# A change to a kernel

A Trainium2 kernel in raw Bass. Each change is traced through the code before it is run; then its result is given, and at the end why.

## The inputs

From the reference program:

~~~python
D_MODEL = 1024
BATCH = 1
SEQ = 2048
DEPTH = 1
DEC_BATCH = 8
DEC_SEQ = 4
PAST_LEN = 2048
PAGE_SIZE = 128
W_GROUP = D_MODEL // 4
D_MIX = 4 * W_GROUP
N_HEADS = 4
HEAD_DIM = W_GROUP // N_HEADS
N_IN_COLS = 9 * W_GROUP
CONV_A = 4
CONV_B = 3
RGLRU_C = 8.0
POOL_WINDOWS = (2, 4, 8, 16)
POOL_BUF = max(POOL_WINDOWS) - 1
POOL_GROUP = W_GROUP // len(POOL_WINDOWS)
D_FF = 4 * D_MODEL
Q_BLOCK = 128
SB_BIAS_INIT = -7.0
ALPHA = (2.0 * DEPTH) ** 0.25
BETA = (8.0 * DEPTH) ** -0.25
LN_EPS = 1e-5
kernel_name = "hybrid_parallel_heads_decode_step"
~~~

The reference program's inputs, by name, type and shape:

~~~text
x_prompt: float32 [1, 2048, 1024]
x_sample: float32 [8, 4, 1024]
cache_k: float32 [1, 160, 128, 4, 64]
cache_v: float32 [1, 160, 128, 4, 64]
state_rglru_h: float32 [1, 8, 256]
state_conv_a: float32 [1, 8, 3, 256]
state_conv_b: float32 [1, 8, 2, 256]
state_pool: float32 [1, 8, 15, 256]
page_table: int32 [8, 16]
ln_in_g: float32 [1024]
ln_in_b: float32 [1024]
w_in: float32 [1, 1024, 2304]
conv_a_w: float32 [1, 4, 256]
conv_a_b: float32 [1, 256]
lru_wa: float32 [1, 4, 64, 64]
lru_ba: float32 [1, 256]
lru_wx: float32 [1, 4, 64, 64]
lru_bx: float32 [1, 256]
lru_lambda: float32 [1, 256]
conv_b_w: float32 [1, 3, 256]
sb_bias: float32 [1, 4]
pool_w: float32 [1, 4, 64, 64]
pool_scale: float32 [1, 256]
w_out: float32 [1, 1024, 1024]
ln1_g: float32 [1, 1024]
ln1_b: float32 [1, 1024]
w_ff1: float32 [1, 1024, 4096]
w_ff2: float32 [1, 4096, 1024]
ln2_g: float32 [1, 1024]
ln2_b: float32 [1, 1024]
~~~

## The kernel

This version passes the check below. Parts that the changes do not touch are left out, as marked.

~~~python
from contextlib import ExitStack, contextmanager
import numpy as np
import concourse.bass as bass
from concourse import mybir
F32 = mybir.dt.float32
F32R = mybir.dt.float32r
I32 = mybir.dt.int32
ACT = mybir.ActivationFunctionType
ALU = mybir.AluOpType
P = 128
D = 1024
KT = D // P
SEQ = 2048
DECB, DECT = 8, 4
SMP = DECB * DECT
TOK = SEQ + SMP
BLK = 416
NB = TOK // BLK
ROW = 104
NR = BLK // ROW
NC_IN = 18
FT = 32
HF = FT // 2
NN = 8
# ... lines 25 to 35 left out
HD = 64
# ... lines 37 to 46 left out
EPS = 1e-5
RC = 8.0
BUFA, BUFB, BUFP = 3, 2, 15
WINDOWS = (2, 4, 8, 16)
FAR = -1e30
XA, GA, XB, GB, GC, Q, K, V, XP = range(9)
ORDER = [(g, c) for g in (XA, GA, XB, GC, GB, XP, K, V, Q) for c in (0, 1)]
AT = {gc: n for n, gc in enumerate(ORDER)}
K0 = AT[K, 0]
# ... lines 56 to 63 stand in the diff
    return tile[:, a:a + DECB * (halo + DECT)].rearrange("p (b t) -> p b t", b=DECB)
def new_of(tile):
    return tile[:, SEQ:TOK].rearrange("p (b t) -> p b t", b=DECB)
def tile_of(t, k):
    return t[:, bass.ds(k, 1), :].rearrange("p o t -> p (o t)")
# ... lines 69 to 103 left out
SLOTS = N_UNITS + 4
SHARE = (50, 50, SLOTS - ALONE - 100)
SLOT_AT = {}
for _b, _n in enumerate(SHARE):
    for _j in range(_n):
# ... lines 109 to 114 stand in the diff
    return v, i, CHW if a < c else (i + 1) * P, a == c
def build(nc, x_all, w_all, pvec, lnp, rows2, gates_a, gates_x, poolw, sbh, sbr, masks, ident_d, ck, cv, ptab,
          st_h, st_a, st_b, st_p, y_out, kv_out, so_out):
    ctx = ExitStack()
    with ctx:
        def sb(name, shape, dt=F32, stack=ctx):
            return stack.enter_context(nc.sbuf_tensor(name, shape, dt))
        def sem(name):
            return ctx.enter_context(nc.semaphore(name))
        proj_d = nc.dram_tensor("proj_scratch", (NC_IN, P, TOK), F32, kind="Internal").ap()
        x1_d = nc.dram_tensor("x1_scratch", (KT, P, TOK), F32, kind="Internal").ap()
        y_d = nc.dram_tensor("mixed_scratch", (KT, P, TOK), F32, kind="Internal").ap()
# ... lines 127 to 129 left out
        PS = ctx.enter_context(nc.psum_tensor("PS", [P, 8, 512], F32))
        ident = sb("ident", [P, P])
        raw = sb("w_raw", [P, 2, KT * P])
        wh = sb("w_hi", [P, 2, KT * P], F32R)
        wl = sb("w_lo", [P, 2, KT * P], F32R)
        pv = sb("pv", [P, 2, NPV])
        ln_gb = sb("ln_gb", [P, 4, KT])
# ... lines 137 to 140 left out
        bn = sb("bn", [P, 4, 2, 6])
        mv = sb("mv", [P, 4, 2])
        var = sb("var", [P, 4])
        std = sb("std", [P, 4])
        rstd = sb("rstd", [P, 4])
        nmr = sb("nmr", [P, 4])
        gsel = sb("gsel", [P, 2, 3, P])
        lam = sb("lam", [P, 2, 8])
        so = sb("so", [P, 2, SO_N])
        ptb = sb("ptb", [1, DECB * NPG], I32)
        tri = sb("tri", [P, P])
# ... lines 152 to 165 stand in the diff
            MW = SEQ + BUFP + DECB * (BUFP + DECT)
            mx = [sb(f"mx{n}", [P, MW], F32, e2) for n in range(8)]
            qbd = sb("qbd", [P, 2368], F32, e2)
            kqs = sb("kqs", [P, 6, SMP], F32, e2)
            kpg = sb("kpg", [P, RING, 4, 2 * P], F32, e2)
# ... lines 171 to 175 left out
        with ExitStack() as e:
            whc = sb("w_hi_c", [P, KT * P], F32R, e)
            wlc = sb("w_lo_c", [P, KT * P], F32R, e)
            ah = sb("a_hi", [P, KT, BLK], F32R, e)
            al = sb("a_lo", [P, KT, BLK], F32R, e)
            hh = sb("h_hi", [P, KT, BLK], F32R, e)
            hl = sb("h_lo", [P, KT, BLK], F32R, e)
            acc = sb("mlp_sum", [P, KT, BLK], F32, e)
            xr = sb("x_residual", [P, KT, BLK], F32, e)
# ... lines 185 to 209 left out
                    ycs = sb("ycs", [P, 2, SMP], F32, e4)
        def w_hi(n):
            return wh[:, n % 3, :] if n % 3 < 2 else whc[:, :]
        def w_lo(n):
            return wl[:, n % 3, :] if n % 3 < 2 else wlc[:, :]
# ... lines 215 to 227 stand in the diff
        s_xc, s_gps, s_gev = sem("xc_made"), sem("gate_product_done"), sem("gate_evacuated")
        s_mxa, s_mxv = sem("mix_act_made"), sem("mix_dve_made")
        s_mst = [sem("ya_stored"), sem("yb_stored"), sem("yd_stored")]
        s_lam = sem("lambda_step")
        s_mfree = sem("mix_tiles_free")
# ... lines 233 to 257 left out
        s_xfa, s_xfd = sem("x_full_even_made"), sem("x_full_odd_made")
# ... lines 259 to 261 left out
        def wait_apart(eng, sem, value):
            eng.wait_ge(sem, value)
            eng.nop(nofuse=True)
        class Tally:
            def __init__(self, eng, sem):
                self.eng, self.sem, self.base, self.n = eng, sem, 0, 0
            def up(self, ins):
                ins.then_inc(self.sem, 1)
                self.n += 1
            def sync(self):
                wait_apart(self.eng, self.sem, self.base + self.n)
# ... lines 273 to 276 left out
            def loop(self, count, per):
                base, n = self.base, self.n
                with self.eng.Fori(0, count) as i:
                    self.base, self.n = base + n + i * per, 0
                    yield i
                    assert self.n == per, (self.n, per)
                self.base, self.n = base, n + count * per
        block = ctx.enter_context(nc.Block())
        @block.sync
        def _(sp):
            n_const = [0]
# ... lines 288 to 328 stand in the diff
                    sp.dma_start(kqs[:, 2 * n + c, :], src[t + c, :, SEQ:TOK]).then_inc(s_kqs, 16)
            sp.wait_ge(s_pt, 16)
            with sp.Fori(0, NPG // 4) as c:
                for b in range(DECB):
                    ids = [sp.value_load(ptb[0:1, bass.ds(c * 4 + (b * NPG + g), 1)], min_val=0, max_val=ck.shape[0] - 1)
                           for g in range(4)]
                    sp.wait_ge(s_ktr, c * DECB + (b + 1))
                    for g in range(4):
                        sp.dma_start(kpg[:, b % RING, g, :], ck[bass.ds(ids[g], 1)].rearrange("o p n -> p (o n)")).then_inc(
# ... lines 338 to 344 left out
            def load_weights(n):
                sp.wait_ge(s_wl, n + (NC_IN - 1))
                sp.dma_start(raw[:, n % 2, :], w_all[tile_at(n)]).then_inc(s_raw[n % 2], 16)
# ... lines 348 to 367 left out
            def load_v(v):
# ... lines 369 to 371 left out
                sp.dma_start(vst[:, :], kv_out[2 + h // 2, HD * (h % 2):HD * (h % 2) + HD, a * CHW:(a + 1) * CHW]).then_inc(s_vin2, 16)
# ... lines 373 to 384 left out
            def cols(b):
                return slice(b * BLK, (b + 1) * BLK)
            def load_x1(b):
                if b:
                    sp.wait_ge(s_fev, (b - 1) * FT + KT)
                sp.dma_start(xr[:, :, :], x1_d[:, :, cols(b)].rearrange("k p t -> p k t")).then_inc(s_x1in, 16)
            def load_y(b):
                if b:
                    sp.wait_ge(s_bt, NB * KT + b * KT)
                if b > 1:
                    sp.wait_ge(s_out, 16 * NR * (b - 1))
                for k in (0, 6):
                    w = 4 if k == 0 else 2
                    sp.dma_start(yin[:, k:k + w, :], y_d[k:k + w, :, cols(b)].rearrange("k p t -> p k t")).then_inc(s_yin, 16)
            def load_y_attention(b):
# ... lines 400 to 402 left out
                sp.dma_start(yin[:, 4:6, :], y_d[4:6, :, cols(b)].rearrange("k p t -> p k t")).then_inc(s_yin2, 16)
            def store_row(b, j):
                sp.wait_ge(s_row, b * NR + j + 1)
                sp.dma_start(y_out[b * BLK + j * ROW:b * BLK + (j + 1) * ROW], nat3[0:ROW, j, :]).then_inc(s_out, 16)
# ... lines 407 to 410 left out
            def sample_pages(m):
# ... lines 412 to 416 left out
                for g, page in enumerate(ids):
                    sp.dma_start(vpg[:, c, g, :], cv[bass.ds(page, 1)].rearrange("o p n -> p (o n)")).then_inc(s_vin[c], 16)
# ... lines 419 to 434 left out
            for n in range(N_STEPS):
# ... lines 436 to 451 left out
                if b == 3:
# ... lines 453 to 456 left out
                    if r == 44:
                        sp.wait_ge(s_yse, 4)
                        for c in range(2):
                            sp.dma_start(y_d[4 + c, :, SEQ:TOK], ycs[:, c, :]).then_inc(s_yst, 16)
            for j in range(NR):
                store_row(NB - 1, j)
# ... lines 463 to 500 stand in the diff
                pe.wait_ge(s_xc, 2 * c + (1 if what < 2 else 2))
                src = mx[2] if what < 2 else mx[5]
                for a in range(0, TOK, CHW):
                    w = min(CHW, TOK - a)
                    if mixed >= 2:
                        pe.wait_ge(s_gev, mixed - 1)
                    pe.matmul(PS[:, 6 + mixed % 2, 0:w], gsel[:, c, what, :], src[:, a:a + w], start=True, stop=True).then_inc(s_gps, 1)
# ... lines 508 to 510 left out
            def keys(c):
                for b in range(DECB + 1):
                    if b < DECB:
                        pe.wait_ge(s_kin[b % RING], c * (64 * DECB // RING) + 64 * (b // RING + 1))
                        pe.wait_ge(s_kte, c * DECB + (b + 1))
                        for h in range(2):
                            for g in range(4):
                                ins = pe.transpose(PS[:, 2 * (b % 2) + h, g * P:(g + 1) * P],
                                                   kpg[:, b % RING, g, h * P:(h + 1) * P], ident[:, :])
# ... lines 520 to 530 left out
            for c in range(2):
                pe.transpose(PS[0:SMP, 6 + c, 0:P], kqs[:, 4 + c, :], ident[:, :]).then_inc(s_vnt, 1)
            pe.wait_ge(s_qbd, 4)
            pe.sem_inc(s_ktr, RING)
            pe.sem_inc(s_kmm, 2)
            pe.sem_inc(s_sns, 1)
# ... lines 537 to 558 left out
            pe.transpose(PS[0:DECT, 5, 0:P], sS[:, PAST:PAST + DECT], ident[:, :]).then_inc(s_wtr, 1)
# ... lines 560 to 593 left out
            def weigh(v):
# ... lines 595 to 599 left out
                for j in range(4):
                    first = j * P if a == c else 0
# ... lines 602 to 644 left out
            def dense(n):
                kind, b, q, i = step_at(n)
                pe.wait_ge(s_wl, n + (NC_IN + 1))
# ... lines 648 to 652 left out
                for g, k in enumerate(order):
                    if i == 0:
                        if kind == "down":
                            pe.wait_ge(s_hl, b * FT + q * KT + k + 1)
                        elif kind == "up" and q == 0:
                            pe.wait_ge(s_xl, (NB + b) * KT + k + 1)
                        elif kind == "out" and g % 2 == 0:
                            pe.wait_ge(s_yl, b * 4 + g // 2 + 1)
                    w_h, w_l = w_hi(n)[:, k * P:(k + 1) * P], w_lo(n)[:, k * P:(k + 1) * P]
                    pe.matmul(out, w_h, mh_[:, k, :], start=(g == 0), stop=False)
                    pe.matmul(out, w_h, ml_[:, k, :], start=False, stop=False)
                    ins = pe.matmul(out, w_l, mh_[:, k, :], start=False, stop=(g == KT - 1))
# ... lines 665 to 667 left out
            def forward(src, e, j, lnb):
                for k in range(KT):
                    bank = 4 + 2 * (j % 2) + k // 4
                    ins = pe.transpose(PS[0:ROW, bank, (k % 4) * P:(k % 4 + 1) * P], src[:, k, j * ROW:(j + 1) * ROW], ident[:, :])
                ins.then_inc(s_ft, 1)
            def norm1_row(b, j):
                if j == 0:
                    pe.wait_ge(s_oev, (b + 1) * KT)
                if j >= 2:
                    pe.wait_ge(s_nat, NATB + b * NR + j - 1)
                forward(xr, 0, j, 0)
            def norm1_back(b, ks):
                for k in ks:
# ... lines 681 to 687 stand in the diff
                    ins.then_inc(s_bt, 1)
            def norm2_row(b, j):
                if j == 0:
                    pe.wait_ge(s_fev, (b + 1) * FT)
                if j >= 2:
                    pe.wait_ge(s_row, b * NR + j - 1)
# ... lines 694 to 696 left out
            for n in range(N_STEPS):
                b, r = divmod(n - KT, STEPS_B)
                if n == KT:
                    attention_paused(ALONE)
                    for j in range(NR):
                        norm1_row(0, j)
                    norm1_back(0, range(KT))
                if b >= 0:
# ... lines 705 to 715 left out
                    if b >= 1 and r == 8:
                        pe.wait_ge(s_row, b * NR)
                    if b == 3 and 8 <= r < 40:
                        sample_values(r - 8)
                if n in SLOT_AT:
                    attention(SLOT_AT[n])
                dense(n)
            for j in range(NR):
                norm2_row(NB - 1, j)
# ... lines 725 to 762 stand in the diff
                    w = min(CHW, TOK - a)
                    act.wait_ge(s_gps, n + 1)
                    act.activation(dst[:, a:a + w], PS[:, 6 + n % 2, 0:w], func, bias=bias, scale=scale).then_inc(s_gev, 1)
                    n += 1
                return n
            act.wait_ge(s_vnt, 2)
            for c in range(2):
                act.activation(vnat[:, c * P:(c + 1) * P], PS[0:SMP, 6 + c, 0:P], ACT.Copy).then_inc(s_vnat, 1)
            act.sem_inc(s_kte, 2)
            n = 0
            act.wait_ge(s_const, CONST_ALL)
            act.wait_ge(s_lam, 1)
            own.up(act.activation(lam[:, :, 1], lam[:, :, 0], ACT.Exp, scale=-1.0))
# ... lines 776 to 789 left out
            def pooled(c):
# ... lines 791 to 794 left out
                act.sem_inc(s_mxa, 1)
            def new_scores():
                act.wait_ge(s_zn, 1)
                act.activation(sS[:, PAST:PAST + DECT], PS[:, 5, 0:DECT], ACT.Sigmoid, bias=bias_h[:, NH:NH + 1], scale=HD ** -0.5)
                act.activation(nS[:, PAST:PAST + DECT], PS[:, 5, 0:DECT], ACT.Sigmoid, bias=nbias_h[:, NH:NH + 1],
                               scale=-HD ** -0.5).then_inc(s_sns, 1)
            def keys(c):
                for b in range(DECB):
                    act.wait_ge(s_ktr, c * DECB + (b + RING + 1))
                    act.wait_ge(s_kmm, c * DECB + (b + 1))
                    act.activation(kts[:, b % 2, :, :], PS[:, 2 * (b % 2):2 * (b % 2) + 2, :], ACT.Copy).then_inc(s_kte, 1)
# ... lines 806 to 808 left out
                act.activation(nS[:, own_c], PS[:, 4, :], ACT.Sigmoid, bias=nbias_h[:, NH:NH + 1], scale=-HD ** -0.5).then_inc(s_sns, 1)
# ... lines 810 to 817 left out
            for g in range(4):
                act.wait_ge(s_wtr, g + 1)
                act.activation(wtS[:, 4 * g:4 * g + 4, :].rearrange("p a b -> p (a b)"), PS[:, g, :], ACT.Copy).then_inc(s_wte, 1)
            act.wait_ge(s_wtr, 5)
            act.activation(wtN[:, :], PS[0:DECT, 5, 0:P], ACT.Copy).then_inc(s_wte, 1)
            pooled(1)
            def round_q(w):
# ... lines 825 to 827 left out
                act.activation(qs[:, w % 2, :], qst[:, :], ACT.Copy).then_inc(s_qhi, 1)
            def round_k(v):
# ... lines 830 to 832 left out
                act.activation(khl[:, v % 2, 0, :], kst[:, :], ACT.Copy).then_inc(s_khi, 1)
            def round_v(v):
# ... lines 835 to 837 left out
                act.activation(vhl[:, :, 0:HD], PS[:, 4, 0:4 * HD].rearrange("p (j d) -> p j d", d=HD), ACT.Copy).then_inc(s_vhi, 1)
            def sigmoids(t):
# ... lines 840 to 848 left out
                act.activation(nP[:, t % 6, 0:w], PS[:, 6, 0:w], ACT.Sigmoid, scale=-HD ** -0.5, bias=nbias_h[:, h:h + 1]).then_inc(s_sn, 1)
            def round_w(t):
# ... lines 851 to 855 left out
                act.activation(wth[:, 0:nj, i * P:(i + 1) * P], PS[:, 5 + 2 * (t % 2), 0:w].rearrange("p (j q) -> p j q", q=P),
                               ACT.Copy).then_inc(s_wth, 1)
            def low_part(w):
# ... lines 859 to 861 left out
                act.activation(ytm[:, :], PS[HD:P, 3, :], ACT.Copy).then_inc(s_ylow, 1)
# ... lines 863 to 875 left out
            def hi_ahead(n):
# ... lines 877 to 880 left out
                act.wait_ge(s_raw[n % 2], 16 * (NC_IN // 2 + 1 + n // 2))
                act.activation(w_hi(n), raw[:, n % 2, :], ACT.Copy).then_inc(s_wh, 1)
            def hidden(n):
# ... lines 884 to 888 left out
                act.activation(hf[:, f % 2, :], PS[:, n % 3, 0:BLK], ACT.Relu).then_inc(s_r, 1)
# ... lines 890 to 892 left out
                act.activation(hh[:, i, :], hf[:, f % 2, :], ACT.Copy).then_inc(s_hh, 1)
            def split_y(b, g):
# ... lines 895 to 901 left out
                act.activation(ah[:, k:k + 2, :], yin[:, k:k + 2, :], ACT.Copy).then_inc(s_yh, 1)
            def row_std(e):
                j = e % NR
                act.wait_ge(s_ve, NB + e + 1)
                act.activation(std[0:ROW, j:j + 1], var[0:ROW, j:j + 1], ACT.Sqrt).then_inc(s_std, 1)
            def row_norm(e, n1):
                j = e % NR
                act.wait_ge(s_nmr, NB + n1 + 1)
                bank = 4 + 2 * (j % 2)
                if j == 0:
                    act.wait_ge(s_yl, (n1 // NR + 1) * 4)
                norm(PS[0:ROW, bank:bank + 2, :].rearrange("p a b -> p (a b)"), nat3[0:ROW, j, :], j, j)
            def norm1_rows(b, js):
                e = NR * max(0, 2 * b - 1)
                for j in js:
                    row_std(e + j)
                for j in js:
                    row_norm(e + j, b * NR + j)
            def norm1_back(b, ks):
                for k in ks:
                    if k % 2 == 0:
# ... lines 923 to 931 stand in the diff
            round_q(0)
            round_k(0)
            for tau in range(ALONE):
                attention(tau)
            for g in range(4):
# ... lines 937 to 959 left out
                        norm1_back(b, (6, 7))
                    if b >= 1 and r in (1, 3, 5, 7):
                        norm2_std(b - 1, r // 2)
            for j in range(NR):
                norm2_std(NB - 1, j)
# ... lines 965 to 1020 stand in the diff
            def conv(dst, src, c, col, taps, halo, bias):
                ext = ext_of(src, halo)
                dst_s = dst[:, SEQ:TOK].rearrange("p (b t) -> p b t", b=DECB)
                for j in range(taps):
                    for d_, s_ in ((dst[:, 0:SEQ], src[:, j:j + SEQ]), (dst_s, ext[:, :, j:j + DECT])):
                        if j == 0:
                            own.up(dve.tensor_scalar(d_, s_, pv[:, c, col:col + 1], bias, ALU.mult, ALU.add))
                        else:
                            own.up(dve.scalar_tensor_tensor(out=d_, in0=s_, scalar=pv[:, c, col + j:col + j + 1], in1=d_,
                                                            op0=ALU.mult, op1=ALU.add))
                    own.sync()
            dve.wait_ge(s_const, CONST_ALL)
            op(dve.tensor_scalar(nbias_h[:, :], bias_h[:, :], -1.0, None, ALU.mult))
            L = lambda n: lam[:, :, n]
            lamv = pv[:, :, PLAM]
            op(dve.tensor_scalar(L(4), lamv, -1.0, None, ALU.mult))
            dve.tensor_tensor(L(0), lamv, L(4), ALU.max).then_inc(s_lam, 1)
            dve.wait_ge(s_act, 1)
            dve.tensor_scalar(L(2), L(1), 1.0, None, ALU.add).then_inc(s_lam, 1)
# ... lines 1040 to 1049 left out
            dve.tensor_scalar(L(7), L(5), RC / 2, None, ALU.mult).then_inc(s_lam, 1)
            op(dve.memset(qbd[:, :], 0.0))
            dve.wait_ge(s_kqs, 96)
            for h in range(NH):
                rows = slice(HD * (h % 2), HD * (h % 2) + HD)
                a = (h // 2) * P + h * DECT
                dst = qbd[rows, a:a + DECB * 272].rearrange("p (b s) -> p b s", s=272)[:, :, 0:DECT]
                dve.tensor_copy(dst, kqs[rows, h // 2, :].rearrange("p (b t) -> p b t", b=DECB)).then_inc(s_qbd, 1)
            def sample_weights():
# ... lines 1059 to 1066 left out
                dve.tensor_tensor(sS[:, :], sS[:, :], pS[:, 1:W + 1], ALU.mult).then_inc(s_ws, 1)
            for c in range(2):
# ... lines 1069 to 1071 left out
                dve.sem_inc(s_xc, 1)
# ... lines 1073 to 1093 left out
                dve.tensor_tensor(T(6), T(6), T(1), ALU.mult).then_inc(s_mxv, 1)
                dve.wait_ge(s_mxv, 2 * c + 1)
                dve.sem_inc(s_mfree, 1)
# ... lines 1097 to 1107 left out
                dve.tensor_tensor(T(4), T(4), T(2), ALU.mult).then_inc(s_mxv, 1)
                dve.wait_ge(s_mxv, 2 * c + 2)
                dve.sem_inc(s_mfree, 1)
# ... lines 1111 to 1143 left out
                dve.sem_inc(s_xc, 1)
                dve.sem_inc(s_mfree, 1)
            def round_q(w):
                dve.wait_ge(s_qhi, w + 1)
                dve.tensor_tensor(qs[HD:P, w % 2, :], qst[HD:P, :], qs[HD:P, w % 2, :].bitcast(F32), ALU.subtract).then_inc(s_qlo, 1)
            def round_k(v):
                dve.wait_ge(s_khi, v + 1)
                dve.tensor_tensor(khl[:, v % 2, 1, :], kst[:, :], khl[:, v % 2, 0, :].bitcast(F32), ALU.subtract).then_inc(s_klo, 1)
            def round_v(v):
                dve.wait_ge(s_vhi, v + 1)
                dve.tensor_tensor(vhl[:, :, HD:P], PS[:, 4, 0:4 * HD].rearrange("p (j d) -> p j d", d=HD), vhl[:, :, 0:HD].bitcast(F32),
                                  ALU.subtract).then_inc(s_vlo, 1)
# ... lines 1156 to 1162 left out
            def mult(t):
# ... lines 1164 to 1190 left out
            def lo_ahead(n):
                if n >= N_STEPS:
                    return
                dve.wait_ge(s_wh, n + (NC_IN + 1))
                dve.tensor_tensor(w_lo(n), raw[:, n % 2, :], w_hi(n).bitcast(F32), ALU.subtract).then_inc(s_wl, 1)
            def result(n):
# ... lines 1197 to 1199 left out
                if kind == "out":
                    if o == 0:
                        dve.wait_ge(s_x1in, 16 * (b + 1))
                    dve.scalar_tensor_tensor(out=xr[:, o, :], in0=xr[:, o, :], scalar=ALPHA, in1=ps, op0=ALU.mult,
                                             op1=ALU.add).then_inc(s_oev, 1)
                elif q == 0:
                    if o == 0 and b:
                        dve.wait_ge(s_ft, NR * (2 * b + 1))
                    dve.scalar_tensor_tensor(out=acc[:, o, :], in0=xr[:, o, :], scalar=ALPHA, in1=ps, op0=ALU.mult,
                                             op1=ALU.add).then_inc(s_fev, 1)
                else:
                    dve.tensor_tensor(acc[:, o, :], acc[:, o, :], ps, ALU.add).then_inc(s_fev, 1)
            def hidden_lo(n):
# ... lines 1213 to 1215 left out
                dve.tensor_tensor(hl[:, i, :], hf[:, f % 2, :], hh[:, i, :].bitcast(F32), ALU.subtract).then_inc(s_hl, 1)
            def split_y(b, g):
                k = KORD[2 * g]
                dve.wait_ge(s_yh, b * 4 + g + 1)
                dve.tensor_tensor(al[:, k:k + 2, :], yin[:, k:k + 2, :], ah[:, k:k + 2, :].bitcast(F32), ALU.subtract).then_inc(s_yl, 1)
            def row_var(e):
# ... lines 1222 to 1228 left out
                dve.tensor_scalar(var[0:ROW, j:j + 1], mv[0:ROW, j, 1:2], EPS, None, ALU.add).then_inc(s_ve, 1)
            def row_rstd(e):
                j = e % NR
                dve.wait_ge(s_std, NB + e + 1)
                op(dve.reciprocal(rstd[0:ROW, j:j + 1], std[0:ROW, j:j + 1]))
            def norm1_rows(b, js):
# ... lines 1235 to 1237 left out
                for j in js:
                    row_rstd(e + j)
                    dve.scalar_tensor_tensor(out=nmr[0:ROW, j:j + 1], in0=mv[0:ROW, j, 0:1], scalar=-1.0,
                                             in1=rstd[0:ROW, j:j + 1], op0=ALU.mult, op1=ALU.mult).then_inc(s_nmr, 1)
            def norm1_back(b, ks):
                for k in ks:
                    if k % 2:
                        dve.wait_ge(s_bt, (NB + b) * KT + k + 1)
                        dve.tensor_scalar(xr[:, k, :], PS[:, 4 + k % 4, 0:BLK], ln_gb[:, 2, k:k + 1], ln_gb[:, 3, k:k + 1],
                                          ALU.mult, ALU.add).then_inc(s_xfd, 1)
                for k in ks:
                    dve.wait_ge(s_xh, (NB + b) * KT + k + 1)
                    dve.tensor_tensor(al[:, k, :], xr[:, k, :], ah[:, k, :].bitcast(F32), ALU.subtract).then_inc(s_xl, 1)
            def norm2_row(b, j):
# ... lines 1252 to 1260 left out
                dve.scalar_tensor_tensor(out=row, in0=row, scalar=rstd[0:ROW, j:j + 1], in1=gb2[0:ROW, 1, :], op0=ALU.mult,
                                         op1=ALU.add).then_inc(s_row, 1)
            def sample_result():
                dve.wait_ge(s_vnuse, DECB)
                for h in range(NH):
                    rows = slice(HD * (h % 2), HD * (h % 2) + HD)
                    src = PS[rows, 3, 64 * (h // 2):64 * (h // 2) + DECB * 8].rearrange("p (b s) -> p b s", s=8)
                    src = src[:, :, DECT * (h % 2):DECT * (h % 2) + DECT]
                    dve.tensor_copy(ycs[rows, h // 2, :].rearrange("p (b t) -> p b t", b=DECB), src).then_inc(s_yse, 1)
# ... lines 1270 to 1309 left out
            for j in range(NR):
                norm2_row(NB - 1, j)
        @block.gpsimd
        def _(pool):
            own = Tally(pool, s_pool)
# ... lines 1315 to 1322 stand in the diff
                for dst, t in ((mx[0][:, BUFA:BUFA + SEQ], XA), (mx[1][:, 0:SEQ], GA)):
                    pool.dma_start(dst, proj_d[AT[t, c], :, 0:SEQ]).then_inc(s_mld[0], 16)
                pool.dma_start(ext_of(mx[0], BUFA)[:, :, BUFA:], new_of(proj_d[AT[XA, c]])).then_inc(s_mld[0], 16)
                pool.dma_start(ext_of(mx[0], BUFA)[:, :, 0:BUFA], st_a[c]).then_inc(s_mld[0], 16)
                pool.dma_start(mx[1][:, SEQ:TOK], proj_d[AT[GA, c], :, SEQ:TOK]).then_inc(s_mld[0], 16)
                pool.dma_start(hs[:, c, :], st_h[c]).then_inc(s_mld[0], 16)
                pool.wait_ge(s_mxv, 2 * c + 1)
                pool.dma_start(y_d[0 + c], mx[6][:, 0:TOK]).then_inc(s_mst[0], 16)
                pool.wait_ge(s_mfree, 3 * c + 1)
                pool.dma_start(mx[0][:, 0:TOK], proj_d[AT[XB, c]]).then_inc(s_mld[1], 16)
                pool.dma_start(mx[1][:, 0:TOK], proj_d[AT[GC, c]]).then_inc(s_mld[1], 16)
                pool.dma_start(mx[2][:, 0:TOK], proj_d[AT[GB, c]]).then_inc(s_mld[1], 16)
                pool.dma_start(ext_of(mx[3], BUFB)[:, :, 0:BUFB], st_b[c]).then_inc(s_mld[1], 16)
                pool.wait_ge(s_mxv, 2 * c + 2)
                pool.dma_start(y_d[2 + c], mx[4][:, 0:TOK]).then_inc(s_mst[1], 16)
                pool.wait_ge(s_mfree, 3 * c + 2)
                pool.dma_start(mx[0][:, BUFP:BUFP + SEQ], proj_d[AT[XP, c], :, 0:SEQ]).then_inc(s_mld[2], 16)
                pool.dma_start(ext_of(mx[0], BUFP)[:, :, BUFP:], new_of(proj_d[AT[XP, c]])).then_inc(s_mld[2], 16)
                pool.dma_start(ext_of(mx[0], BUFP)[:, :, 0:BUFP], st_p[c]).then_inc(s_mld[2], 16)
                pool.wait_ge(s_mxa, c + 1)
                pool.dma_start(y_d[6 + c], mx[6][:, 0:TOK]).then_inc(s_mst[2], 16)
# ... lines 1344 to 1361 left out
def kernel(**inputs):
# ... lines 1363 to 1370 left out
    w_all = np.concatenate([w_in, w_o, w_1[:NN]] + iteration)
# ... lines 1372 to 1418 left out
~~~

## The check

Each version is built for the chip and then run in the instruction-level simulator with its race detector on. The run must end, and the outputs must be finite and agree with the reference within bounds. A version can fail by a data race, a semaphore race, a deadlock, NaN or inf, wrong values, a read of memory that it has not written, or a refusal by the build. The simulator fills memory that was never written with NaN and refuses most reads of bytes that still belong to an earlier tile.

## Change 1, to the kernel above

~~~diff
--- before.py
+++ after.py
@@ -56,8 +56,8 @@
 PCW, PCB, PBA, PBX, PLAM, PBW, PSC, PINV, NPV = 0, 4, 5, 6, 7, 8, 11, 12, 13
 SO_H, SO_A, SO_B, SO_P = 0, 1 + DECB, 1 + DECB + BUFA * (1 + DECB), 1 + DECB + (BUFA + BUFB) * (1 + DECB)
 SO_N = (1 + DECB) * (1 + BUFA + BUFB + BUFP)
-NAT0 = NR
-NATB = NAT0 + NR * NB
+NATB = NR * NB
+XFB = NB * KT // 2
 CONST_ALL = 16 * 18
 def ext_of(tile, halo):
     a = SEQ + halo
@@ -109,6 +109,15 @@
         SLOT_AT[base_of(_b) + 8 + _j] = ALONE + sum(SHARE[:_b]) + _j
 KORD = (0, 1, 2, 3, 6, 7, 4, 5)
 NEED = (4, 8, 12, 16, 16)
+GRP = 4
+P_STEPS = [(p, b) for b in range(NB) for p in range(GRP)] + [(p, b) for p in range(GRP, NC_IN) for b in range(NB)]
+N_P = len(P_STEPS)
+STG = 4
+STORES = [16 * len(range(u, N_P, STG)) for u in range(STG)]
+def p_slot(p):
+    return (p + 2) % 4
+def last_p_step(p):
+    return max(j for j, (q, b) in enumerate(P_STEPS) if q == p)
 def unit(t):
     v, i = divmod(t, 4)
     c, h, a = SETS[v]
@@ -152,14 +161,28 @@
         above = sb("above_diagonal", [P, P], F32R)
         ident_r = sb("ident_r", [P, P], F32R)
         with ExitStack() as e1:
-            xh = sb("x_hi", [P, KT, TOK], F32R, e1)
-            xl = sb("x_lo", [P, KT, TOK], F32R, e1)
+            whp = sb("w_hi_p", [P, 2, KT * P], F32R, e1)
+            wlp = sb("w_lo_p", [P, 2, KT * P], F32R, e1)
+            xha = sb("x_hi", [P, NB - 1, KT, BLK], F32R, e1)
+            xla = sb("x_lo", [P, NB - 1, KT, BLK], F32R, e1)
+            rows_a = sb("rows_a", [P, NR, D], F32, e1)
+            xf = sb("x_full", [P, 4, BLK], F32, e1)
+            stage = sb("stage", [P, STG, BLK], F32, e1)
             with ExitStack() as e:
-                xin = sb("xin", [P, NR, D], F32, e)
-                nat1 = sb("nat1", [P, NR, D], F32, e)
-                t1 = sb("t1", [P, KT, BLK], F32, e)
+                xhb = sb("x_hi_last", [P, KT, BLK], F32R, e)
+                xlb = sb("x_lo_last", [P, KT, BLK], F32R, e)
             with ExitStack() as e:
-                stage = sb("stage", [P, 2, TOK], F32, e)
+                rows_b = sb("rows_b", [P, NR, D], F32, e)
+        def x_hi(b):
+            return xha[:, b, :, :] if b < NB - 1 else xhb[:, :, :]
+        def x_lo(b):
+            return xla[:, b, :, :] if b < NB - 1 else xlb[:, :, :]
+        def x_rows(b):
+            return rows_b if b % 2 else rows_a
+        def wp_hi(p):
+            return wh[:, p_slot(p), :] if p_slot(p) < 2 else whp[:, p_slot(p) - 2, :]
+        def wp_lo(p):
+            return wl[:, p_slot(p), :] if p_slot(p) < 2 else wlp[:, p_slot(p) - 2, :]
         with ExitStack() as e2:
             wtS = sb("wtS", [P, NPG, P], F32, e2)
             wtN = sb("wtN", [DECT, P], F32, e2)
@@ -215,13 +238,13 @@
         s_const = sem("const_in")
         s_raw = [sem("raw_in0"), sem("raw_in1")]
         s_wh, s_wl = sem("w_hi_made"), sem("w_lo_made")
-        s_xin, s_t1st = sem("xin_in"), sem("x1_stored")
+        s_xin, s_t1st = [sem("xin_in_a"), sem("xin_in_b")], sem("x1_stored")
         s_ve, s_std, s_nmr = sem("var_made"), sem("std_made"), sem("nmr_made")
         s_nat = sem("tile_normalised")
         s_bt = sem("back_transposed")
-        s_xh, s_xf, s_xl = sem("x_hi_made"), sem("x_full_made"), sem("x_lo_made")
-        s_grp, s_ev1 = sem("proj_group_done"), sem("proj_evacuated")
-        s_stg = [sem("stage_stored0"), sem("stage_stored1")]
+        s_xh, s_xl = sem("x_hi_made"), sem("x_lo_made")
+        s_pst, s_ev1 = sem("proj_step_done"), sem("proj_evacuated")
+        s_stg = [sem(f"stage_stored{n}") for n in range(STG)]
         s_act, s_dve, s_pool = sem("act_own"), sem("dve_own"), sem("pool_own")
         s_mld = [sem("mix_loaded_a"), sem("mix_loaded_b"), sem("mix_loaded_d")]
         s_mzero = sem("mix_halo_zeroed")
@@ -288,41 +311,67 @@
             def const(dst, src):
                 sp.dma_start(dst, src).then_inc(s_const, 16)
                 n_const[0] += 16
-            def load_raw(slot, tile):
-                sp.dma_start(raw[:, slot, :], w_all[bass.ds(tile, 1)].rearrange("o p n -> p (o n)")).then_inc(
-                    s_raw[slot], 16)
-            sp.sem_inc(s_nat, NAT0)
+            def load_raw(p):
+                if p >= 2:
+                    sp.wait_ge(s_wl, p - 1)
+                sp.dma_start(raw[:, p % 2, :], w_all[p]).then_inc(s_raw[p % 2], 16)
+            def load_rows(b):
+                if b >= 2:
+                    sp.wait_ge(s_bt, (b - 1) * KT)
+                for j in range(NR):
+                    at = b * BLK + j * ROW
+                    sp.dma_start(x_rows(b)[0:ROW, j, :], x_all[at:at + ROW]).then_inc(s_xin[b % 2], 16)
+            def store_x1(b, k):
+                sp.wait_ge(s_xfa, b * 4 + k // 2 + 1)
+                sp.wait_ge(s_xfd, b * 4 + k // 2 + 1)
+                sp.dma_start(x1_d[k:k + 2, :, b * BLK:(b + 1) * BLK].rearrange("k p t -> p k t"), xf[:, k % 4:k % 4 + 2, :]).then_inc(s_t1st, 16)
+            def store_stage(j):
+                p, b = P_STEPS[j]
+                dst = kv_out[p - K0] if K0 <= p < K0 + 4 else proj_d[p]
+                sp.wait_ge(s_ev1, j + 1)
+                sp.dma_start(dst[:, b * BLK:(b + 1) * BLK], stage[:, j % STG, :]).then_inc(s_stg[j % STG], 16)
             const(ident[:, :], ident_d)
             const(ln_gb[:, :, :], lnp)
-            load_raw(0, 0)
-            load_raw(1, 1)
-            with sp.Fori(0, NB) as b:
-                sp.wait_ge(s_nat, b * NR + NAT0)
-                sp.dma_start(xin[0:ROW], x_all[bass.ds(b * BLK, BLK)].rearrange("(j p) d -> p j d", p=ROW)).then_inc(
-                    s_xin, 16)
+            load_rows(0)
+            load_raw(0)
+            load_raw(1)
+            load_rows(1)
+            load_raw(2)
+            load_raw(3)
             const(pv[:, :, :], pvec)
             const(mask[:, :], masks)
             const(bias_h[:, 0:NH], sbh)
             const(bias_h[:, NH:NH + 1], sbr)
+            load_raw(4)
+            load_raw(5)
+            for b in range(NB):
+                store_x1(b, 0)
+                if b:
+                    store_stage(b * GRP - 4)
+                    store_stage(b * GRP - 3)
+                store_x1(b, 2)
+                if b:
+                    store_stage(b * GRP - 2)
+                store_x1(b, 4)
+                store_x1(b, 6)
+                if b + 2 < NB:
+                    load_rows(b + 2)
+                if b:
+                    store_stage(b * GRP - 1)
             sp.wait_ge(s_mzero, 1)
             for c in range(2):
                 for n, src in enumerate((gates_a, gates_x, poolw)):
                     for h in range(2):
                         const(gsel[HD * h:HD * h + HD, c, n, HD * h:HD * h + HD], src[2 * c + h])
             assert n_const[0] == CONST_ALL
-            def proj_steps(first, last, dst):
-                with sp.Fori(first // 2, last // 2) as i:
-                    for u in range(2):
-                        sp.wait_ge(s_wl, i * 2 + (u + 1))
-                        load_raw(u, i * 2 + (u + 2))
-                        sp.wait_ge(s_ev1, i * 10 + (5 * u + 10))
-                        sp.dma_start(dst[bass.ds(i * 2 + (u - (first if dst is kv_out else 0)), 1)].rearrange(
-                            "o p t -> p (o t)"), stage[:, u, :]).then_inc(s_stg[u], 16)
-            proj_steps(0, K0, proj_d)
-            proj_steps(K0, K0 + 4, kv_out)
-            proj_steps(K0 + 4, NC_IN, proj_d)
-            for u in range(2):
-                sp.wait_ge(s_stg[u], 16 * (NC_IN // 2) + 16)
+            for j in range((NB - 1) * GRP, N_P):
+                p, b = P_STEPS[j]
+                store_stage(j)
+                if p >= GRP and b == 1 and p + 2 < NC_IN + 2:
+                    load_raw(p + 2)
+            for u in range(STG):
+                sp.wait_ge(s_stg[u], STORES[u])
+            sp.wait_ge(s_t1st, 16 * NB * 4)
             sp.dma_start(ptb[:, :], ptab).then_inc(s_pt, 16)
             for c in range(2):
                 for n, (src, t) in enumerate(((proj_d, AT[Q, 0]), (kv_out, 0), (kv_out, 2))):
@@ -463,38 +512,42 @@
             sp.wait_ge(s_out, 16 * NR * NB)
         @block.tensor
         def _(pe):
-            def back(b, base, nat, ks=range(KT)):
-                for k in ks:
-                    if k >= 4:
-                        pe.wait_ge(s_xf, b * KT + (base + k - 3))
-                    for j in range(NR):
-                        ins = pe.transpose(PS[:, 4 + k % 4, j * ROW:(j + 1) * ROW], nat[0:ROW, j, k * P:(k + 1) * P],
-                                           ident[0:ROW, 0:ROW])
-                    ins.then_inc(s_bt, 1)
-            def step(slot, out, moving, first, last):
+            def turn_back(b, k):
+                if k == 0:
+                    pe.wait_ge(s_nat, NR * (b + 1))
+                if k >= 4 or b:
+                    pe.wait_ge(s_xfd if k % 2 else s_xfa, b * 4 + (k - 4) // 2 + 1)
+                for j in range(NR):
+                    ins = pe.transpose(PS[:, 4 + k % 4, j * ROW:(j + 1) * ROW], x_rows(b)[0:ROW, j, k * P:(k + 1) * P],
+                                       ident[0:ROW, 0:ROW])
+                ins.then_inc(s_bt, 1)
+            def project(j):
+                p, b = P_STEPS[j]
+                pe.wait_ge(s_wl, p + 1)
+                if j >= 3:
+                    pe.wait_ge(s_ev1, j - 2)
+                out = PS[:, j % 3, 0:BLK]
                 for k in range(KT):
-                    mh, ml = moving(k)
-                    w_h, w_l = wh[:, slot, k * P:(k + 1) * P], wl[:, slot, k * P:(k + 1) * P]
-                    pe.matmul(out, w_h, mh, start=(first and k == 0), stop=False)
-                    pe.matmul(out, w_h, ml, start=False, stop=False)
-                    ins = pe.matmul(out, w_l, mh, start=False, stop=(last and k == KT - 1))
-                return ins
+                    if p == 0:
+                        pe.wait_ge(s_xl, b * KT + k + 1)
+                    w_h, w_l = wp_hi(p)[:, k * P:(k + 1) * P], wp_lo(p)[:, k * P:(k + 1) * P]
+                    pe.matmul(out, w_h, x_hi(b)[:, k, :], start=(k == 0), stop=False)
+                    pe.matmul(out, w_h, x_lo(b)[:, k, :], start=False, stop=False)
+                    ins = pe.matmul(out, w_l, x_hi(b)[:, k, :], start=False, stop=(k == KT - 1))
+                ins.then_inc(s_pst, 1)
             pe.wait_ge(s_const, 32)
-            with pe.Fori(0, NB) as b:
-                pe.wait_ge(s_nat, b * NR + (NAT0 + NR))
-                back(b, 0, nat1)
-            pe.wait_ge(s_xh, NB * KT)
-            pe.wait_ge(s_xl, NB * KT)
-            with pe.Fori(0, NC_IN // 2) as i:
-                for u in range(2):
-                    pe.wait_ge(s_wh, i * 2 + (u + 1))
-                    pe.wait_ge(s_wl, i * 2 + (u + 1))
-                    for b in range(NB):
-                        pe.wait_ge(s_ev1, i * 10 + (5 * u + b + 1))
-                        cols = slice(b * BLK, (b + 1) * BLK)
-                        step(u, PS[:, b, 0:BLK], lambda k: (xh[:, k, cols], xl[:, k, cols]), True, True).then_inc(s_grp, 1)
+            for k in range(KT):
+                turn_back(0, k)
+            for b in range(NB):
+                for p in range(GRP):
+                    if b + 1 < NB and p >= 2:
+                        for k in range(4 * p - 8, 4 * p - 4):
+                            turn_back(b + 1, k)
+                    project(b * GRP + p)
+            for j in range(NB * GRP, N_P):
+                project(j)
             pe.wait_ge(s_const, CONST_ALL)
-            pe.wait_ge(s_ev1, NB * NC_IN + NB)
+            pe.wait_ge(s_ev1, N_P)
             mixed = 0
             def mixer_product(c, what):
                 nonlocal mixed
@@ -681,7 +734,7 @@
                     if k == 0:
                         pe.wait_ge(s_nat, NATB + b * NR + NR)
                     if k >= 4:
-                        pe.wait_ge(s_xfd if k % 2 else s_xfa, b * 4 + (k - 4) // 2 + 1)
+                        pe.wait_ge(s_xfd if k % 2 else s_xfa, XFB + b * 4 + (k - 4) // 2 + 1)
                     for j in range(NR):
                         ins = pe.transpose(PS[:, 4 + k % 4, j * ROW:(j + 1) * ROW], nat3[0:ROW, j, k * P:(k + 1) * P],
                                            ident[0:ROW, 0:ROW])
@@ -725,38 +778,68 @@
         @block.scalar
         def _(act):
             own = Tally(act, s_act)
-            def split_hi(slot, uses):
-                act.wait_ge(s_raw[slot], uses * 16)
-                act.activation(wh[:, slot, :], raw[:, slot, :], ACT.Copy).then_inc(s_wh, 1)
+            def split_hi(p):
+                act.wait_ge(s_raw[p % 2], 16 * (p // 2 + 1))
+                if p >= 4:
+                    act.wait_ge(s_pst, last_p_step(p - 4) + 1)
+                act.activation(wp_hi(p), raw[:, p % 2, :], ACT.Copy).then_inc(s_wh, 1)
             def norm(src, dst, j, col):
                 act.activation(dst, src, ACT.Identity, bias=nmr[0:ROW, col:col + 1], scale=rstd[0:ROW, col:col + 1]).then_inc(s_nat, 1)
-            def back_hi(b, base, full, hi, ks=range(KT)):
-                for k in ks:
-                    wait_apart(act, s_xf, b * KT + (base + k + 1))
-                    act.activation(hi(k), full[:, k, :], ACT.Copy).then_inc(s_xh, 1)
-            act.wait_ge(s_const, 32)
-            split_hi(0, 1)
-            split_hi(1, 1)
-            with act.Fori(0, NB) as b:
+            def block_std(b):
                 act.wait_ge(s_ve, b + 1)
                 act.activation(std[0:ROW, :], var[0:ROW, :], ACT.Sqrt).then_inc(s_std, 1)
+            def block_norm(b):
                 act.wait_ge(s_nmr, b + 1)
                 for j in range(NR):
-                    norm(xin[0:ROW, j, :], nat1[0:ROW, j, :], j, j)
-                back_hi(b, 0, t1, lambda k: xh[:, k, bass.ds(b * BLK, BLK)])
-                act.wait_ge(s_xf, b * KT + KT)
-                act.dma_start(x1_d[:, :, bass.ds(b * BLK, BLK)].rearrange("k p t -> p k t"), t1[:, :, :]).then_inc(s_t1st, 16)
-            act.sem_inc(s_ev1, 5)
-            act.sem_inc(s_stg[0], 16)
-            act.sem_inc(s_stg[1], 16)
-            act.wait_ge(s_t1st, 16 * NB + 16)
-            with act.Fori(0, NC_IN // 2) as i:
-                for u in range(2):
-                    act.wait_ge(s_stg[u], i * 16 + 16)
-                    for b in range(NB):
-                        act.wait_ge(s_grp, i * 10 + (5 * u + b + 1))
-                        act.activation(stage[:, u, b * BLK:(b + 1) * BLK], PS[:, b, 0:BLK], ACT.Copy).then_inc(s_ev1, 1)
-                    split_hi(u, i + 2)
+                    norm(x_rows(b)[0:ROW, j, :], x_rows(b)[0:ROW, j, :], j, j)
+            def block_back(b, ks):
+                for k in ks:
+                    if k % 2 == 0:
+                        q = b * 4 + k // 2
+                        act.wait_ge(s_bt, b * KT + k + 1)
+                        if q >= 2:
+                            act.wait_ge(s_t1st, 16 * (q - 1))
+                            act.wait_ge(s_xl, b * KT + k - 3)
+                        act.activation(xf[:, k % 4, :], PS[:, 4 + k % 4, 0:BLK], ACT.Identity, bias=ln_gb[:, 1, k:k + 1],
+                                       scale=ln_gb[:, 0, k:k + 1]).then_inc(s_xfa, 1)
+                        wait_apart(act, s_xfa, b * 4 + k // 2 + 1)
+                    else:
+                        act.wait_ge(s_xfd, b * 4 + k // 2 + 1)
+                    act.activation(x_hi(b)[:, k, :], xf[:, k % 4, :], ACT.Copy).then_inc(s_xh, 1)
+            def put_out(j):
+                act.wait_ge(s_pst, j + 1)
+                if j >= STG:
+                    act.wait_ge(s_stg[j % STG], 16 * (j // STG))
+                act.activation(stage[:, j % STG, :], PS[:, j % 3, 0:BLK], ACT.Copy).then_inc(s_ev1, 1)
+            act.wait_ge(s_const, 32)
+            block_std(0)
+            block_norm(0)
+            split_hi(0)
+            block_std(1)
+            for b in range(NB):
+                j = (b - 1) * GRP
+                if b:
+                    put_out(j)
+                    put_out(j + 1)
+                block_back(b, range(4))
+                if b:
+                    put_out(j + 2)
+                block_back(b, range(4, KT))
+                if b == 0:
+                    split_hi(1)
+                    split_hi(2)
+                    split_hi(3)
+                if b + 1 < NB:
+                    block_norm(b + 1)
+                if b + 2 < NB:
+                    block_std(b + 2)
+                if b:
+                    put_out(j + 3)
+            for j in range((NB - 1) * GRP, N_P):
+                p, b = P_STEPS[j]
+                put_out(j)
+                if b == NB - 1 and p + 4 < NC_IN + 2:
+                    split_hi(p + 4)
             def gates(n0, c, dst, func, bias, scale=1.0):
                 n = n0
                 for a in range(0, TOK, CHW):
@@ -923,9 +1006,9 @@
                         act.wait_ge(s_bt, (NB + b) * KT + k + 1)
                         act.activation(xr[:, k, :], PS[:, 4 + k % 4, 0:BLK], ACT.Identity, bias=ln_gb[:, 3, k:k + 1],
                                        scale=ln_gb[:, 2, k:k + 1]).then_inc(s_xfa, 1)
-                        wait_apart(act, s_xfa, b * 4 + k // 2 + 1)
+                        wait_apart(act, s_xfa, XFB + b * 4 + k // 2 + 1)
                     else:
-                        act.wait_ge(s_xfd, b * 4 + k // 2 + 1)
+                        act.wait_ge(s_xfd, XFB + b * 4 + k // 2 + 1)
                     act.activation(ah[:, k, :], xr[:, k, :], ACT.Copy).then_inc(s_xh, 1)
             def norm2_std(b, j):
                 row_std(NR * min(2 * b + 2, 2 * NB - 1) + j)
@@ -965,56 +1048,72 @@
         @block.vector
         def _(dve):
             own = Tally(dve, s_dve)
-            def split_lo(slot, n_hi):
-                dve.wait_ge(s_wh, n_hi)
-                dve.tensor_tensor(wl[:, slot, :], raw[:, slot, :], wh[:, slot, :].bitcast(F32), ALU.subtract).then_inc(s_wl, 1)
-            def moments(srcs, width, seq):
-                for j, src in enumerate(srcs):
+            def split_lo(p):
+                dve.wait_ge(s_wh, p + 1)
+                dve.tensor_tensor(wp_lo(p), raw[:, p % 2, :], wp_hi(p).bitcast(F32), ALU.subtract).then_inc(s_wl, 1)
+            def block_var(b):
+                dve.wait_ge(s_xin[b % 2], 16 * NR * (b // 2 + 1))
+                for j in range(NR):
                     for h in range(2):
-                        ins = dve.bn_stats(bn[0:ROW, j, h, :], src[:, h * 512:(h + 1) * 512])
+                        ins = dve.bn_stats(bn[0:ROW, j, h, :], x_rows(b)[0:ROW, j, h * 512:(h + 1) * 512])
                 own.up(ins)
                 own.sync()
-                for j in range(width):
+                if b:
+                    dve.wait_ge(s_nmr, b)
+                for j in range(NR):
                     ins = dve.bn_aggr(mv[0:ROW, j, :], bn[0:ROW, j, :, :])
                 own.up(ins)
                 own.sync()
-                dve.tensor_scalar(var[0:ROW, 0:width], mv[0:ROW, 0:width, 1], EPS, None, ALU.add).then_inc(s_ve, 1)
-                dve.wait_ge(s_std, seq + 1)
-                own.up(dve.reciprocal(rstd[0:ROW, 0:width], std[0:ROW, 0:width]))
+                if b:
+                    dve.wait_ge(s_std, b)
+                dve.tensor_scalar(var[0:ROW, :], mv[0:ROW, :, 1], EPS, None, ALU.add).then_inc(s_ve, 1)
+            def block_nmr(b):
+                dve.wait_ge(s_std, b + 1)
+                if b:
+                    dve.wait_ge(s_nat, NR * b)
+                own.up(dve.reciprocal(rstd[0:ROW, :], std[0:ROW, :]))
                 own.sync()
-                dve.scalar_tensor_tensor(out=nmr[0:ROW, 0:width], in0=mv[0:ROW, 0:width, 0], scalar=-1.0,
-                                         in1=rstd[0:ROW, 0:width], op0=ALU.mult, op1=ALU.mult).then_inc(s_nmr, 1)
-            def back_lo(b, base, full, hi, lo, which, ks=range(KT)):
-                ks = list(ks)
-                for n in range(len(ks) + 1):
-                    if n < len(ks):
-                        k = ks[n]
-                        dve.wait_ge(s_bt, b * KT + (base + k + 1))
-                        dve.tensor_scalar(full(k), PS[:, 4 + k % 4, 0:BLK], ln_gb[:, which, k:k + 1], ln_gb[:, which + 1, k:k + 1],
-                                          ALU.mult, ALU.add).then_inc(s_xf, 1)
-                    if n:
-                        k = ks[n - 1]
-                        dve.wait_ge(s_xf, b * KT + (base + k + 1))
-                        dve.wait_ge(s_xh, b * KT + (base + k + 1))
-                        dve.tensor_tensor(lo(k), full(k), hi(k).bitcast(F32), ALU.subtract).then_inc(s_xl, 1)
+                dve.scalar_tensor_tensor(out=nmr[0:ROW, :], in0=mv[0:ROW, :, 0], scalar=-1.0, in1=rstd[0:ROW, :], op0=ALU.mult,
+                                         op1=ALU.mult).then_inc(s_nmr, 1)
+            def block_back(b, ks):
+                for k in ks:
+                    if k % 2:
+                        q = b * 4 + k // 2
+                        dve.wait_ge(s_bt, b * KT + k + 1)
+                        if q >= 2:
+                            dve.wait_ge(s_t1st, 16 * (q - 1))
+                            dve.wait_ge(s_xh, b * KT + k - 3)
+                        dve.tensor_scalar(xf[:, k % 4, :], PS[:, 4 + k % 4, 0:BLK], ln_gb[:, 0, k:k + 1], ln_gb[:, 1, k:k + 1],
+                                          ALU.mult, ALU.add).then_inc(s_xfd, 1)
+                        for d in (k - 1, k):
+                            dve.wait_ge(s_xh, b * KT + d + 1)
+                            dve.tensor_tensor(x_lo(b)[:, d, :], xf[:, d % 4, :], x_hi(b)[:, d, :].bitcast(F32), ALU.subtract).then_inc(s_xl, 1)
             dve.memset(gsel[:, :, :, :], 0.0).then_inc(s_mzero, 1)
             dve.wait_ge(s_tri, 1)
             dve.tensor_copy(above[:, :], tri[:, :])
-            dve.sem_inc(s_t1st, 16)
             dve.wait_ge(s_const, 32)
             dve.tensor_copy(ident_r[:, :], ident[:, :]).then_inc(s_sel, 1)
-            split_lo(0, 1)
-            split_lo(1, 2)
-            with own.loop(NB, 3) as b:
-                dve.wait_ge(s_xin, b * 16 + 16)
-                moments([xin[0:ROW, j, :] for j in range(NR)], NR, b)
-                dve.wait_ge(s_t1st, b * 16 + 16)
-                cols = bass.ds(b * BLK, BLK)
-                back_lo(b, 0, lambda k: t1[:, k, :], lambda k: xh[:, k, cols], lambda k: xl[:, k, cols], 0)
-            with dve.Fori(0, NC_IN // 2) as i:
-                for u in range(2):
-                    dve.wait_ge(s_grp, i * 10 + (5 * u + 5))
-                    split_lo(u, i * 2 + (u + 3))
+            block_var(0)
+            block_nmr(0)
+            split_lo(0)
+            block_var(1)
+            for b in range(NB):
+                block_back(b, range(4))
+                if b + 1 < NB:
+                    block_nmr(b + 1)
+                block_back(b, range(4, KT))
+                if b == 0:
+                    split_lo(1)
+                    split_lo(2)
+                    split_lo(3)
+                if b + 2 < NB:
+                    block_var(b + 2)
+            for p in range(GRP, NC_IN + 2):
+                split_lo(p)
+            dve.wait_ge(s_pst, N_P)
+            for u in range(STG):
+                dve.wait_ge(s_stg[u], STORES[u])
+            dve.wait_ge(s_t1st, 16 * NB * 4)
             def op(ins):
                 own.up(ins)
                 own.sync()
@@ -1315,8 +1414,8 @@
             own.op(pool.memset(tri[:, :], 0.0))
             pool.affine_select(out=tri[:, :], in_=tri[:, :], compare_op=ALU.is_gt, fill=FAR, base=0, pattern=[[-1, P]],
                                channel_multiplier=1).then_inc(s_tri, 1)
-            for u in range(2):
-                pool.wait_ge(s_stg[u], 16 * (NC_IN // 2) + 16)
+            for u in range(STG):
+                pool.wait_ge(s_stg[u], STORES[u])
             for c in range(2):
                 if c:
                     pool.wait_ge(s_mfree, 3 * c)
~~~

### Trace

1. Hunks in order.
- Constants: `NATB` becomes 16+4=20 less 4, that is `NR * NB` = 20; `XFB` = 20 is new.
- Schedule tables: `P_STEPS` has 4*5 + 14*5 = 90 entries; `STORES`, `p_slot` and `last_p_step` are new.
- SBUF: `whp`, `wlp`, `xha`, `xla`, `rows_a`, `xf`, `stage` with 4 slots; `xhb`/`xlb` share bytes with `rows_b`.
- Semaphores: `s_xin` becomes a pair, `s_xf` and `s_grp` go, `s_pst` comes, `s_stg` grows to four.
- SP: new load/store order, x1 stores moved here from ACT, raw loads with a `s_wl` wait.
- PE: `turn_back`, `project`, banks 0-2 for results and 4-7 for transposes.
- MLP part: `XFB` added to the `s_xfa`/`s_xfd` waits, on PE and ACT.
- ACT: split, norm, back and put_out rewritten. The three start credits (`s_ev1`, `s_stg`) are removed.
- DVE: block functions rewritten, `dve.sem_inc(s_t1st, 16)` removed.
- Pool: waits for all four `s_stg`.

2. Does the space still fit? Old peak of the e1 scope: xh and xl 66560 each, plus xin 16384, nat1 16384, t1 13312, total 179200 bytes per partition. New: 8192+8192+53248+53248+16384+6656+6656 = 152576, plus max(26624, 16384) = 179200. The totals are identical, so the old fit carries over.

3. `rows_b` overlaps `xhb` and the first 3072 bytes of `xlb`. Can block 4 write over rows still in use? `rows_b` holds blocks 1 and 3. The first write of `xhb` is in ACT `block_back(4, ...)`, after `act.wait_ge(s_bt, b * KT + k + 1)` = 33. PE raises that only after all 32 transposes groups of blocks 0 to 3, and the Trainium skill's TensorE page says matmuls complete in program order. The line closes it.

4. Weight slots and totals. `p_slot(0..3)` = 2, 3, 0, 1, and p=18, 19 give slots 0 and 1, which `w_hi(0)`, `w_hi(1)` read. Raw loads: p=0..5, then `load_raw(p + 2)` for p=4..17, giving 6..19: 20 loads, ten per slot. `s_wl` ends at 20, matching `n + (NC_IN + 1)` for n=0. `s_xfa` ends the first phase at 5*4 = 20 = `XFB`. Counts agree.

5. First block, start of each queue. SP issues ident, ln_gb, rows 0, raw 0, raw 1, rows 1. DVE `block_var(0)` waits `s_xin[0]` >= 64, exactly four row loads. It raises `s_ve`; ACT `block_std(0)` raises `s_std`; DVE `block_nmr(0)` raises `s_nmr`; ACT `block_norm(0)` brings `s_nat` to 4. Statistics reuse for block 1: `bn` is rewritten after the own-sync of block 0's `bn_aggr`; `mv` after `dve.wait_ge(s_nmr, b)`, `var` after `dve.wait_ge(s_std, b)`. No race there. ACT `split_hi(0)` waits `s_raw[0]` >= 16 and raises `s_wh` to 1; DVE `split_lo(0)` raises `s_wl` to 1.

6. PE, block 0: k=0..3 need `s_nat` >= 4 only and fill banks 4-7, `s_bt` = 4. Then k=4 waits `s_xfa` >= 1 and k=5 waits `s_xfd` >= 1. These come from `block_back(0, range(4))`: ACT k=0 has q=0, k=2 has q=1, so no `s_t1st` wait; DVE k=1 and k=3 likewise. They bring `s_xfa` = 2, `s_xfd` = 2, `s_xh` = 4, `s_xl` = 4. PE then finishes k=4..7, `s_bt` = 8. This half runs.

7. Second half, k=4. ACT: `q = b * 4 + k // 2` = 2, so `act.wait_ge(s_t1st, 16 * (q - 1))` asks for 16. DVE at k=5: q=2, also 16. Who provides the first 16? The DVE credit is deleted, and the printed increments of `s_t1st` are only in SP's `store_x1`. The first is `store_x1(0, 0)`, whose own waits (`s_xfa` >= 1, `s_xfd` >= 1) are already met. So the question is whether SP can reach it.

8. SP order before it: `load_rows(1)`, `load_raw(2)`, `load_raw(3)`, three constants with the mask and biases, `load_raw(4)`, `load_raw(5)`, then the loop with `store_x1(b, 0)`. `load_raw` has `if p >= 2: sp.wait_ge(s_wl, p - 1)`. p=2 asks 1: met by `split_lo(0)`. p=3 asks 2, which needs `split_lo(1)`.

9. Where is `split_lo(1)`? On DVE it stands in `if b == 0:` after `block_back(b, range(4, KT))`. On ACT, `split_hi(1)`, which it needs through `s_wh` >= 2, also stands after `block_back(b, range(4, KT))`. Both come after the waits of step 7. Could any other instruction raise `s_wl` earlier? The printed first-phase increments are all in `split_lo`, and DVE's order before that point is `split_lo(0)`, `block_var(1)`, `block_back(0, range(4))`, `block_nmr(1)`, `block_back(0, range(4, KT))`. `lo_ahead` belongs to the later phase of the same queue.

10. Is `block_nmr(1)` itself an earlier stop? It needs `s_std` >= 2 from `block_std(1)`, placed before ACT's loop, and `s_nat` >= 4. Rows 1 were loaded by SP before `load_raw(2)`. It passes, so DVE stops at k=5, not sooner.

11. The cycle in full: SP holds at `s_wl` >= 2 in `load_raw(3)`. `s_wl` = 2 needs DVE to leave `block_back(0, range(4, KT))`. DVE holds at `s_t1st` >= 16. That needs SP's `store_x1(0, 0)`, behind `load_raw(3)`. ACT holds at the same `s_t1st` value. PE, in `project(0)`, holds at `s_xl` >= 5. Pool waits `s_stg` values that never come. Each queue issues its waits in program order, so no timing breaks the loop.

12. Remaining places. Even without that stop, `load_raw(4)` and `load_raw(5)` need `s_wl` >= 3 and 4, both after the same blocked section, so the same cycle would close there. Handover to e2 goes through `s_stg` totals 368, 368, 352, 352 for 23, 23, 22, 22 stores, which match; Pool omits `s_t1st`, but its first mixer loads go to `mx[0]`, `mx[1]` and `hs`. The exact offsets sit partly in left-out lines. `s_t1st` is also one count shared by several x1 stores in flight, which the Trainium skill's DMA page warns about; before the stop no x1 store is issued, so that concern lies behind the stop.

13. Weighing: the cycle of step 11 is certain on every schedule and lies in the first block, before any result is stored. No space fault or race was found in the instructions that run before it. The shared-count concern of step 12 is only possible and comes later. The forecast is a hang: SP at `load_raw(3)`, with DVE and ACT waiting for the first x1 store.

Verdict before the run: it deadlocks (chance of passing: 3 in 100).

### Result

The version deadlocked.

~~~text
DeadlockException: Deadlock detected!
simulate(): machine quiescent with 40 timeline(s) still parked — deadlock:
  core 0 I-19613: parked on SemWait { wait: SyncWait { sync_type: semaphore, id: 107, ant_name: Some("x1_stored"), wait_mode: sem_ge_imm, wait_value: Some(16), wait_reg: None }, receive_overhead_ns: 4 }
  core 0 I-24888: parked on SemWait { wait: SyncWait { sync_type: semaphore, id: 107, ant_name: Some("x1_stored"), wait_mode: sem_ge_imm, wait_value: Some(16), wait_reg: None }, receive_overhead_ns: 11 }
  core 0 I-29042: parked on SemWait { wait: SyncWait { sync_type: semaphore, id: 117, ant_name: Some("stage_stored0"), wait_mode: sem_ge_imm, wait_value: Some(368), wait_reg: None }, receive_overhead_ns: 8 }
  core 0 I-4039: parked on SemWait { wait: SyncWait { sync_type: semaphore, id: 114, ant_name: Some("x_lo_made"), wait_mode: sem_ge_imm, wait_value: Some(5), wait_reg: None }, receive_overhead_ns: 29 }
~~~

## Trying a fix

Step 11's cycle is the message's: ACT and DVE park on `x1_stored` 16, PE on `x_lo_made` 5, Pool on 368. `load_raw(3)` to `load_raw(5)` belong behind block 0's stores. The same slip recurs: `split_hi(6)` awaits a load placed behind `store_stage(21)`. Step 12's shared count needs ordering.

~~~diff
--- before.py
+++ after.py
@@ -323,4 +323,6 @@
                     sp.dma_start(x_rows(b)[0:ROW, j, :], x_all[at:at + ROW]).then_inc(s_xin[b % 2], 16)
             def store_x1(b, k):
+                if b or k:
+                    sp.wait_ge(s_t1st, 16 * (b * 4 + k // 2))
                 sp.wait_ge(s_xfa, b * 4 + k // 2 + 1)
                 sp.wait_ge(s_xfd, b * 4 + k // 2 + 1)
@@ -338,11 +340,8 @@
             load_rows(1)
             load_raw(2)
-            load_raw(3)
             const(pv[:, :, :], pvec)
             const(mask[:, :], masks)
             const(bias_h[:, 0:NH], sbh)
             const(bias_h[:, NH:NH + 1], sbr)
-            load_raw(4)
-            load_raw(5)
             for b in range(NB):
                 store_x1(b, 0)
@@ -355,4 +354,8 @@
                 store_x1(b, 4)
                 store_x1(b, 6)
+                if b == 0:
+                    load_raw(3)
+                    load_raw(4)
+                    load_raw(5)
                 if b + 2 < NB:
                     load_rows(b + 2)
@@ -368,6 +371,6 @@
                 p, b = P_STEPS[j]
                 store_stage(j)
-                if p >= GRP and b == 1 and p + 2 < NC_IN + 2:
-                    load_raw(p + 2)
+                if b == NB - 1 and p + 6 < NC_IN + 2:
+                    load_raw(p + 6)
             for u in range(STG):
                 sp.wait_ge(s_stg[u], STORES[u])
~~~

Block 0's stores now need no later weights. Loads 6 to 19 each follow the last store of tile `p`, where `split_hi(p + 4)` already has its data; all 20 loads remain. The new wait in `store_x1` puts every increment of `s_t1st` after those already counted. Space is unchanged. The block loops trace through without a cycle, so a pass is likely; a hidden race in the handover to left-out lines is the main risk. Chance of passing: 77 in 100.

The patched version passed the check.

The pass confirms that block 0's stores are now reached and that loads 6 to 19 arrive in time; no run tested a hunk alone, and the patched version was not run on a chip. The deadlocks are cured. The wait in `store_x1` adds more order than needed: SP idles until the earlier x1 store lands, so no two overlap. Two semaphores, one per half of `xf`, would keep that overlap.

## Why change 1 failed

The rule comes from the code: each queue meets its waits in program order, so a store must not stand behind a load whose wait depends on that store. Before the change the x1 stores stood on ACT's queue, DVE's credit of 16 let block 0 start, and raw 0 and 1 were loaded with no wait. A chip would hang too; the Trainium skill's page on debugging hangs names unsatisfiable semaphore waits as a cause.

The trace in hindsight. The forecast of a hang was right, and steps 7 to 11 decided it.
Step 1, "16+4=20 less 4": the old `NATB` was 4+20 = 24, less 4 gives 20.
Step 4, "`s_wl` ends at 20, matching" n=0: `dense(0)` waits for 19; 20 is the wait of n=1.
Step 8, "three constants": four `const` calls stand there.
Step 4 counted raw loads without their order and so missed the second cycle, at tile 6.
Step 12's shared count on `s_t1st` was a real hazard (not run alone): the increments of stores 0 and 1 could together fill 16 before store 0 had landed. In the patched version SP waits for the earlier stores before it issues the next, so any increment that a wait did not count is ordered after those it counted. Step 12's remark on Pool's offsets rests on left-out lines.

To carry over. When loads and stores are merged onto one in-order queue with new waits, follow each wait to its producer and check that nothing the producer waits for sits later on that same queue; matching totals do not show this.
